# A change to a kernel

A Trainium2 kernel in raw Bass. Each change is traced through the code before it is run; then its result is given, and at the end why.

## The inputs

From the reference program:

~~~python
D_MODEL = 1024
BATCH = 1
SEQ = 512
DEPTH = 2
N_MIXERS = 4
HEAD_DIM = 64
N_HEADS = D_MODEL // HEAD_DIM
SWA_KV_HEADS = 4
SWA_WINDOW = 128
SWA_BLOCK = 128
NSA_KV_GROUPS = 2
NSA_CMP_LEN = 32
NSA_CMP_STRIDE = 16
NSA_SEL_LEN = 64
NSA_TOPK = 8
NSA_WINDOW = 512
NSA_QBLOCK = 64
NSA_FORCE_BONUS = 1.0e4
GLA_HEADS = 4
GLA_DK = D_MODEL // 2
GLA_DV = D_MODEL
GLA_GATE_RANK = 16
GLA_TAU = 16.0
GLA_CHUNK = 64
POOL_WINDOWS = (2, 4, 8, 16)
POOL_GROUP = D_MODEL // 4
MEM_LEN = 256
XATTN_HEADS = 4
FFN_DIM = 2816
DN_ALPHA = (2 * DEPTH) ** 0.25
DN_BETA = (8 * DEPTH) ** -0.25
LN_EPS = 1e-5
NEG_INF = -1e30
SWA_IN = N_HEADS * HEAD_DIM + 2 * SWA_KV_HEADS * HEAD_DIM
NSA_IN = N_HEADS * HEAD_DIM + 6 * NSA_KV_GROUPS * HEAD_DIM + 3 * N_HEADS
GLA_IN = 2 * GLA_DK + 2 * GLA_DV + GLA_GATE_RANK
kernel_name = 'hybrid_interleaved_deepnorm_macaron_block'
~~~

The reference program's inputs, by name, type and shape:

~~~text
x: float32 [1, 512, 1024]
mem: float32 [1, 256, 1024]
ln_g: float32 [2, 4, 1024]
ln_b: float32 [2, 4, 1024]
ffn1_w_gate: float32 [2, 1024, 2816]
ffn1_w_up: float32 [2, 1024, 2816]
ffn1_w_down: float32 [2, 2816, 1024]
ffn2_w_gate: float32 [2, 1024, 2816]
ffn2_w_up: float32 [2, 1024, 2816]
ffn2_w_down: float32 [2, 2816, 1024]
xattn_w_q: float32 [2, 1024, 1024]
xattn_w_kv: float32 [2, 1024, 2048]
xattn_w_o: float32 [2, 1024, 1024]
swa_w_in: float32 [1, 1024, 1536]
swa_sinks: float32 [1, 16]
swa_w_out: float32 [1, 1024, 1024]
nsa_w_in: float32 [1, 1024, 1840]
nsa_cmp_pos: float32 [1, 2, 32, 64]
nsa_cmp_w1: float32 [1, 2, 32, 64, 64]
nsa_cmp_w2: float32 [1, 2, 64, 64]
nsa_w_out: float32 [1, 1024, 1024]
gla_w_in: float32 [0, 1024, 3088]
gla_w_gate2: float32 [0, 16, 512]
gla_b_gate: float32 [0, 512]
gla_norm_g: float32 [0, 256]
gla_w_out: float32 [0, 1024, 1024]
pool_w: float32 [0, 4, 256, 256]
pool_scale: float32 [0, 1024]
~~~

## The kernel

This version passes the check below. Parts that the changes do not touch are left out, as marked.

~~~python
from contextlib import ExitStack
import numpy as np
import concourse.bass as bass
from concourse import mybir
ALU = mybir.AluOpType
ACT = mybir.ActivationFunctionType
AX = mybir.AxisListType
F32 = mybir.dt.float32
F32R = mybir.dt.float32r
I32 = mybir.dt.int32
P = 128
D = 1024
KC = D // P
SEQ = 512
NT = SEQ // P
MEM = 256
DEPTH = 2
HEADS = 16
FFN = 2816
FPARTS = (8, 7, 7)
NPAIR = sum(FPARTS)
NCMP = SEQ // 16 - 1
EPS = 1e-5
ALPHA = (2 * DEPTH) ** 0.25
MASKED = -1.0e34
SLOTS = 4
RAW = 3
# ... lines 28 to 33 stand in the diff
        3: ((1, 3, 1), (1, 4, 1)),
        4: ((1, 5, 1), (1, 6, 1)),
        5: ((1, 8, 2), (1, 10, 2), (1, 12, 2), (1, 14, 2), (1, 7, 1))}
FILL_BANK = (5, 7)
OUT_BANK = (7, 6, 5)
UP_BANK = (2, 3, 4, 5)
FIRST_BANK = (2, 3, 4)
S_BANK = (4, 5, 6)
T_BANK = (2, 3)
O_BANK = (0, 1)
Q_BANK = 7
B_MEAN, B_RSTD, B_SHIFT, B_VAR = 0, 1, 2, 3
def head_pairs(kind):
    if kind == "swa":
        return [(i, i + 4) if e == 0 else (8 + i, 12 + i) for i in range(4) for e in range(2)]
    return [(c, c + 8) for c in range(8)]
def slope(head):
    return float(2.0 ** (-8.0 * (head + 1) / HEADS))
class Stage:
    def __init__(self, kind, layer, ln):
        self.kind, self.layer, self.ln = kind, layer, ln
        self.up, self.out, self.fill = [], [], []
        self.slab, self.fill0, self.sem = {}, 0, {}
        self.keeps = ln in KEEPS
class Unit:
    def __init__(self, n, p, half, br, g, idx, i, width):
        self.n, self.p, self.half, self.br, self.g, self.idx, self.i, self.width = n, p, half, br, g, idx, i, width
class Turn:
    def __init__(self, m, p, br, g, parts, at, need):
        self.m, self.p, self.br, self.g, self.parts, self.at, self.need = m, p, br, g, parts, at, need
class Mixer:
    LAG = 5
    BEHIND = 2
    def __init__(self, kind):
        self.kind, self.pairs = kind, head_pairs(kind)
        self.units, self.turns, self.values, self.base = [], [], [], []
        g = 0
        for p in range(8):
            self.base.append(len(self.units))
            first = len(self.values)
            for br in (("swa",) if kind == "swa" else ("sel", "cmp", "win")):
                n0 = len(self.units)
                if br == "cmp":
                    self.units.append(Unit(n0, p, None, br, None, 0, None, 256))
                    self.turn(p, br, None, [(None, 0)], n0 + self.LAG + 1, n0)
                    self.values.append([self.turns[-1]])
                    continue
                for idx in range(2 * NT):
                    i = NT - 1 - idx // 2
                    width = P * (i + 1 if br != "swa" else min(i + 1, 2))
                    self.units.append(Unit(n0 + idx, p, idx % 2, br, g, idx, i, width))
                for j in (3, 2, 1, 0):
                    need = n0 + 7 - 2 * j
                    whole = len(self.queries(j)) <= 2
                    for parts in ([[(0, j), (1, j)]] if whole else [[(0, j)], [(1, j)]]):
                        late = parts[0][0] if j == 0 and not whole else 0
                        self.turn(p, br, g, parts, need + self.LAG + late, need)
                mine = [t for t in self.turns if t.g == g]
                for tiles in (((3, 2), (1, 0)) if br == "swa" else ((3, 2), (1,), (0,))):
                    self.values.append([t for t in mine if t.parts[0][1] in tiles])
                g += 1
            self.values[first:] = sorted(self.values[first:], key=lambda v: v[-1].at)
# ... lines 96 to 101 left out
        self.after = [v[-1].at + self.BEHIND for v in self.values]
# ... lines 103 to 137 left out
    return ["ks0", "ks1", "q0", "v0", "v1"] if kind == "swa" else ["kc", "vc", "ks", "kw", "q0", "vs", "vw", "gl"]
def plan():
    stages, sizes = [], []
    def slab(n=KC):
        sizes.append(n)
        return len(sizes) - 1
    fills = 0
    for ln in range(NLN):
        layer, which = divmod(ln, 4)
        kind = ("ffn", ("swa", "nsa")[layer % 2], "x", "ffn")[which]
        st = Stage(kind, layer, ln)
        st.fill0 = fills
        if kind == "ffn":
            for nf in FPARTS:
                st.up.append([(slab(), slab()) for _ in range(nf)])
                st.out.append([slab(nf) for _ in range(KC)])
        elif kind == "x":
            st.slab = {f"q{c}": slab() for c in range(KC)}
            st.out.append([slab() for _ in range(KC)])
        else:
            st.slab = {name: slab() for name in kv_order(kind)}
            st.slab.update({f"q{p}": slab() for p in range(1, 8)})
            st.out.append([slab() for _ in range(KC)])
        for lay, c, n in FILL.get(ln, ()):
            st.fill.append((lay, c, [slab() for _ in range(n)]))
        fills += len(st.fill)
        stages.append(st)
    return stages, sizes
def build(nc, io):
    stages, sizes = plan()
    total = len(sizes)
    with ExitStack() as ctx:
        def sb(name, shape, dt=F32):
            return ctx.enter_context(nc.sbuf_tensor(name, shape, dt))
        def sem(name):
            return ctx.enter_context(nc.semaphore(name))
        t = sb("t", [P, KC, SEQ])
        x_hi = sb("x_hi", [P, KC, SEQ], F32R)
        x_lo = sb("x_lo", [P, KC, SEQ], F32R)
        h_hi = sb("h_hi", [P, KC, SEQ], F32R)
        h_lo = sb("h_lo", [P, KC, SEQ], F32R)
        w_raw = sb("w_raw", [P, RAW, SLAB])
        w_hi = sb("w_hi", [P, SLOTS, SLAB], F32R)
        w_lo = sb("w_lo", [P, SLOTS, SLAB], F32R)
        memk = sb("memk", [P, 2, KC, MEM], F32R)
        mv = sb("mv", [P, 4096], F32R)
        with nc.sbuf_tensor("ra", [P, 4096], F32R) as ra:
            pass
        rf = sb("rf", [P, 4096])
        with nc.sbuf_tensor("pt", [P, 4, SEQ], F32R) as pt:
            pass
        pf = sb("pf", [P, 4, SEQ])
        f2 = sb("f2", [P, 4096])
        memv = mv[:].rearrange("p (s i d) -> p s i d", s=2, i=2)
        keys = mv[:].rearrange("p (s g k) -> p s g k", s=2, g=4)
        mem_hi = ra[:, 0:2048].rearrange("p (k m) -> p k m", k=KC)
        mem_lo = ra[:, 2048:4096].rearrange("p (k m) -> p k m", k=KC)
        kcmp = ra[:, 3840:3968].rearrange("p (s g n) -> p s g n", s=2, g=2)
        vcmp = rf[:, 3968:4096]
        gated = [f2[:, 512 * i:512 * (i + 1)] for i in range(2)]
        hidden = [f2[:, 1024 + 512 * i:1536 + 512 * i] for i in range(2)]
# ... lines 199 to 204 stand in the diff
        cw1 = f2[:, 2048:4096].rearrange("p (n l e) -> p n l e", n=2, l=8)
        flat = t[:].rearrange("p k s -> p (k s)")
        prob = [a[:, 1280 * i:1280 * (i + 1)] for a in (flat, rf) for i in range(3)]
        scmp = flat[:, 3840:4096]
        stack = [flat[:, 1280 + 1056 * n:1280 + 1056 * (n + 1)] for n in range(2)]
        probx = [flat[:, 1024 * i:1024 * (i + 1)].rearrange("p (i m) -> p i m", i=NT) for i in range(2)]
        lng = sb("lng", [P, NLN, KC])
        lnb = sb("lnb", [P, NLN, KC])
        ones = sb("ones", [P, P])
        ones8 = sb("ones8", [P, P])
        ident = sb("ident", [P, P])
        sinks = sb("sinks", [P, HEADS])
        nsinks = sb("nsinks", [P, HEADS])
        dist = sb("dist", [P, 896])
        eps = sb("eps", [P, 1])
        gates = sb("gates", [P, NT, 48])
        cw2 = sb("cw2", [P, 192])
        cpos = sb("cpos", [P, 64])
        mlp = sb("mlp", [P, 400])
        small = sb("small", [P, 160])
        dist_i = f2[:, 0:896].bitcast(I32)
        negm, sums, rinv = (small[:, 32 * i:32 * (i + 1)] for i in range(3))
        m8, s8, r8, q8 = (small[:, 96 + 8 * i:104 + 8 * i] for i in range(4))
        msq4, var4, std4, rstd4 = (small[:, 128 + 4 * i:132 + 4 * i] for i in range(4))
        cst = small[:, 148:150]
        scratch1 = small[:, 152:153]
        bsb = [mlp[:, 66 * n:66 * n + 66] for n in range(2)]
        ch1 = [mlp[:, 136 + 64 * n:200 + 64 * n] for n in range(2)]
        hsum = [mlp[:, 264 + 64 * n:328 + 64 * n] for n in range(2)]
        bank = [ctx.enter_context(nc.psum_tensor(f"bank{i}", [P, 512], F32)) for i in range(8)]
        raw_landed = [sem(f"raw_landed{i}") for i in range(RAW)]
        hi_ready = sem("hi_ready")
        lo_ready = sem("lo_ready")
        slab_done = sem("slab_done")
        x_in = [sem(f"x_in{i}") for i in range(4)]
        consts_in = sem("consts_in")
        pool_set = sem("pool_set")
        iota_done = sem("iota_done")
        dist_f = sem("dist_f")
        dist_ready = sem("dist_ready")
        mem_in = sem("mem_in")
        mem_hi_ready = sem("mem_hi_ready")
        mem_lo_ready = sem("mem_lo_ready")
        cmp_in = sem("cmp_in")
        sinks_neg = sem("sinks_neg")
        out_done = sem("out_done")
        root_ready = sem("root_ready")
        base_in = sem("base_in")
        x_full = sem("x_full")
        out_free = sem("out_free")
        shift_ready = sem("shift_ready")
        upre = sem("upre")
        dev = sem("dev")
        sq_ready = sem("sq_ready")
        dsum_ready = sem("dsum_ready")
        qsum_ready = sem("qsum_ready")
        mean_tok = sem("mean_tok")
        mean_rep = sem("mean_rep")
        sq_tok = sem("sq_tok")
        msq_ready = sem("msq_ready")
        stat = sem("stat")
# ... lines 266 to 271 stand in the diff
        out_ready = sem("out_ready")
        fill_hi = sem("fill_hi")
        fill_lo = sem("fill_lo")
        for st in stages:
            if st.kind == "ffn":
                names = ("gated", "hidden", "hhi", "hlo")
            elif st.kind == "x":
                names = ("qhi", "qlo", "s", "nm", "p", "rinv", "pn", "t", "hi", "lo", "pv", "ohi", "olo")
            else:
                names = ("khi", "klo", "vhi", "vlo", "qhi", "qlo", "s", "add", "p", "rinv", "pn", "t", "ta", "td",
                         "pv", "ohi", "olo", "chain")
                if st.kind == "nsa":
                    names += ("stk", "stk2", "c1", "bsb", "hsum", "gelu", "c2", "chi", "clo", "gexp", "gate",
                              "zero", "post")
            st.sem = {k: sem(f"{k}_{st.ln}") for k in names}
        mixers = {k: Mixer(k) for k in ("swa", "nsa")}
        final = stages[-1]
        block = ctx.enter_context(nc.Block())
        def slot(s):
            return s % SLOTS
        def kept(st, j):
            return KC * KEEPS.index(st.ln - 1) + j + 1
        def based(st, j):
            return KC * len([n for n in range(1, st.ln) if n - 1 not in KEEPS]) + j + 1
        def out_reads(st, part, j):
            before = sum(KC * (len(s.out) - 1) + 1 for s in stages[:st.ln])
            return before + KC * part + j + 1
        def prob_at(M, u):
            if M.kind == "swa":
                return 257 * u.i - P * (u.i > 0) + 1
            return P * u.i * (u.i + 1) // 2
        def scores_at(M, u):
            return sS[u.half if M.kind == "swa" else u.n % 3]
        def prob_of(u):
            return prob[(2 * u.g + u.half) % 6]
        @block.sync
        def _(sp):
            rows = {7: 0, 8: 0}
            for s, n in enumerate(sizes):
                if s >= RAW:
                    sp.wait_ge(lo_ready, s - RAW + 1)
                sp.dma_start(w_raw[:, s % RAW, 0:n * P], io["w%d" % n][rows[n], :, :]).then_inc(raw_landed[s % RAW], 16)
                rows[n] += 1
            for j in range(KC):
                sp.wait_ge(out_ready, j + 1)
                sp.dma_start(io["out"][:, j, :], t[:, j, :]).then_inc(out_done, 16)
            sp.wait_ge(out_done, 16 * KC)
        @block.gpsimd
        def _(pool):
            at = [0]
            def feed(upto):
                while at[0] <= min(upto, total - 1):
                    s, n = at[0], sizes[at[0]]
                    pool.wait_ge(hi_ready, s + 1)
                    pool.tensor_tensor(w_lo[:, slot(s), 0:n * P], w_raw[:, s % RAW, 0:n * P],
                                       w_hi[:, slot(s), 0:n * P].bitcast(F32), ALU.subtract).then_inc(lo_ready, 1)
                    at[0] += 1
            pool.memset(ident[:], 0.0).then_inc(pool_set, 1)
            pool.memset(ones[:], 1.0 / D).then_inc(pool_set, 1)
            pool.memset(ones8[:], 8.0 / D).then_inc(pool_set, 1)
            pool.memset(eps[:], EPS).then_inc(pool_set, 1)
            pool.iota(dist_i[:, 0:512], [[1, 512]], base=-384, channel_multiplier=-1).then_inc(iota_done, 1)
# ... lines 334 to 380 left out
            def memory_split(n):
                pool.wait_ge(mem_hi_ready, n)
                pool.tensor_tensor(mem_lo, mem_raw, mem_hi.bitcast(F32), ALU.subtract).then_inc(mem_lo_ready, 1)
# ... lines 384 to 386 left out
                if st.kind == "nsa":
                    pool.wait_ge(slab_done, st.slab[order[0]])
                    pool.memset(kcmp.bitcast(F32), 0.0).then_inc(z["zero"], 1)
                    pool.memset(vcmp, 0.0).then_inc(z["zero"], 1)
                    for n in range(2):
                        pool.memset(hsum[n], 0.0).then_inc(z["zero"], 1)
                    pool.wait_ge(x_ready, KC * (st.ln + 1))
                    pool.memset(pcmp, 0.0).then_inc(z["zero"], 1)
                    pool.wait_ge(cmp_in, 32)
                    for n in range(2):
                        pool.tensor_copy(stack[n][:, 1024:1056], cpos[:, 32 * n:32 * n + 32]).then_inc(z["stk"], 1)
                feed(st.slab["q1"] + 1)
                for n in range(M.n + 1):
                    for p, k in M.q_chunks(n):
                        if k == 6:
                            feed(st.slab[f"q{p}"] + 3 if p < 7 else st.out[0][0] + 2)
                    if n == 0:
                        continue
                    u = M.units[n - 1]
                    pool.wait_ge(z["rinv"], M.reciprocals(u))
                    if u.br == "cmp":
                        pc = pcmp[:, :, 0:64].rearrange("p i (h n) -> p i h n", h=2)
                        r = r8.rearrange("p (i h) -> p i h", h=2)[:, :, :, None].to_broadcast([P, NT, 2, 32])
                        pool.tensor_tensor(pc, pc, r, ALU.mult).then_inc(z["pn"], 1)
                        continue
                    at0 = prob_at(M, u)
                    pr = prob_of(u)[:, at0:at0 + u.width]
                    c = 8 * (u.g % 4) + u.idx
                    if st.kind == "swa":
                        pool.tensor_scalar(pr, pr, rinv[:, c:c + 1], None, ALU.mult).then_inc(z["pn"], 1)
                    else:
                        col = 16 * (1 if u.br == "sel" else 2) + 2 * u.p + u.half
                        pool.tensor_scalar(pr, pr, rinv[:, c:c + 1], gates[:, u.i, col:col + 1], ALU.mult,
                                           ALU.mult).then_inc(z["pn"], 1)
                out_bases(st, z["t"], len(M.turns), 2 if st.kind == "swa" else 3)
            def cross(st):
                z = st.sem
                for h in range(4):
                    feed(st.slab[f"q{2 * h + 4}"] if h < 2 else st.out[0][0] + h - 2)
                    for i in range(NT):
                        if i % 2 == 0:
                            pool.wait_ge(z["rinv"], 2 * h + i // 2 + 1)
                        c = 4 * (h % 4) + i
                        pool.tensor_scalar(probx[h % 2][:, i, :], probx[h % 2][:, i, :], rinv[:, c:c + 1], None,
                                           ALU.mult).then_inc(z["pn"], 1)
                    if h < 2:
                        feed(st.slab["q7"] + h)
                out_bases(st, z["t"], 8)
            def norm(st):
                first = (st.fill[-1][2] if st.fill else st.out[-1])[-1] + 1
                for j in range(KC):
                    feed(first + min(j + 1, 3))
                    pool.wait_ge(x_full, kept(stages[st.ln + 1], j))
                    pool.tensor_tensor(x_lo[:, j, :], t[:, j, :], x_hi[:, j, :].bitcast(F32),
                                       ALU.subtract).then_inc(x_ready, 1)
            for st in stages:
                if st.kind == "ffn":
                    ffn(st)
                elif st.kind == "x":
                    cross(st)
                else:
# ... lines 448 to 453 stand in the diff
            at = [0]
            def feed(upto):
                while at[0] <= min(upto, total - 1):
                    s, n = at[0], sizes[at[0]]
                    act.wait_ge(raw_landed[s % RAW], 16 * (s // RAW + 1))
                    if s >= SLOTS:
                        act.wait_ge(slab_done, s - SLOTS + 1)
                    act.activation(w_hi[:, slot(s), 0:n * P], w_raw[:, s % RAW, 0:n * P], ACT.Copy).then_inc(hi_ready, 1)
                    at[0] += 1
            for n in range(4):
                act.dma_start(t[:, 2 * n:2 * n + 2, :], io["x"][:, 2 * n:2 * n + 2, :]).then_inc(x_in[n], 16)
            act.wait_ge(pool_set, 4)
            act.activation(scratch1, eps[:, 0:1], ACT.Silu).then_inc(root_ready, 1)
            feed(0)
            for k in range(KC):
                act.wait_ge(x_in[k // 2], 16)
                act.activation(x_hi[:, k, :], t[:, k, :], ACT.Copy).then_inc(xhi_ready, 1)
                if k in (0, 1):
                    feed(1 + k)
            act.dma_start(lng[:], io["ln_g"]).then_inc(consts_in, 16)
            act.dma_start(lnb[:], io["ln_b"]).then_inc(consts_in, 16)
            act.dma_start(sinks[:], io["sinks"]).then_inc(consts_in, 16)
            act.dma_start(cw2[:], io["cmp_w2"]).then_inc(consts_in, 16)
            def memory_in():
                act.dma_start(mem_raw, io["mem"]).then_inc(mem_in, 16)
            def memory_round(n):
                act.wait_ge(mem_in, 16 * n)
                act.activation(mem_hi, mem_raw, ACT.Copy).then_inc(mem_hi_ready, 1)
            def ffn(st):
                z = st.sem
                def gate(part, n, pair):
                    s = st.up[part][n][0]
                    feed(s + 3)
                    act.wait_ge(slab_done, s + 1)
                    if pair >= 2:
                        act.wait_ge(z["hidden"], pair - 1)
                    act.activation(gated[pair % 2], bank[UP_BANK[2 * pair % 4]][:], ACT.Silu).then_inc(z["gated"], 1)
                    feed(s + 4)
                def hi(n, pair):
                    act.wait_ge(z["hidden"], pair + 1)
                    act.activation(h_hi[:, n, :], hidden[pair % 2], ACT.Copy).then_inc(z["hhi"], 1)
                pair = 0
                for part, nf in enumerate(FPARTS):
                    for n in range(nf):
                        gate(part, n, pair)
                        if n:
                            hi(n - 1, pair - 1)
                        if st.ln == 0 and pair == 2:
                            memory_in()
                        if st.ln == 0 and pair == 6:
                            memory_round(1)
                        pair += 1
                    hi(nf - 1, pair - 1)
                    for j in range(KC):
                        feed(st.out[part][j] + 3)
                        if part == len(FPARTS) - 1:
                            square_chunk(st, j)
            def square_chunk(st, j):
                n0 = KC * st.ln
                if j == 2:
                    act.activation(scratch1, eps[:, 0:1], ACT.Sqrt).then_inc(root_ready, 1)
                act.wait_ge(dev, n0 + j + 1)
                if j >= 2:
                    act.wait_ge(qsum_ready, 7 * st.ln + max(j - 2, 1))
                act.activation(square[j % 2], t[:, j, :], ACT.Square).then_inc(sq_ready, 1)
            def norm(st):
                n0 = KC * st.ln
                done = [0]
                def fill(upto):
                    while done[0] < min(upto, len(st.fill)):
                        lay, c, ss = st.fill[done[0]]
                        act.wait_ge(slab_done, ss[-1] + 1)
                        b = bank[FILL_BANK[done[0] % 2]]
                        if c < KC:
                            act.activation(memk[:, 0, c:c + len(ss), :].rearrange("p c m -> p (c m)"),
                                           b[:, 0:MEM * len(ss)], ACT.Copy).then_inc(fill_hi, 1)
                        else:
                            f = P * (c - KC)
                            act.activation(memv[:, 0, :, f:f + 256], b[:].rearrange("p (i d) -> p i d", i=2),
                                           ACT.Copy).then_inc(fill_hi, 1)
                        done[0] += 1
                def ahead(m):
                    if m < len(st.fill):
                        feed(st.fill[m][2][-1] + SLOTS)
                feed(st.out[-1][-1] + SLOTS)
                act.wait_ge(mean_tok, st.ln + 1)
# ... lines 540 to 545 stand in the diff
                    act.wait_ge(scaled, n0 + j + 1)
                    b = lnb[:, st.ln, j:j + 1]
                    if st is final:
                        act.activation(t[:, j, :], t[:, j, :], ACT.Identity, bias=b).then_inc(out_ready, 1)
                    else:
                        act.activation(x_hi[:, j, :], t[:, j, :], ACT.Identity, bias=b).then_inc(xhi_ready, 1)
                    if st.keeps:
                        act.activation(t[:, j, :], t[:, j, :], ACT.Identity, bias=b).then_inc(x_full, 1)
                    if j == 0:
                        ahead(1)
                    if j in (1, 3, 5):
                        m = (j + 1) // 2
                        fill(m + 1)
                        if m >= 2:
                            ahead(m)
                for m in range(len(st.fill)):
                    fill(m + 1)
                    ahead(m)
            def out_squares(st, load=None):
                for j in range(KC):
                    feed(st.out[0][j] + 3)
                    square_chunk(st, j)
                    if j == 3 and load:
                        memory_round(load)
            def turned(st, M, n):
                z = st.sem
                for tn in M.turns:
                    if tn.at == n and M.on_act(tn.m):
                        w = M.turn_width(tn)
                        act.wait_ge(z["t"], tn.m + 1)
                        if tn.m >= 4:
                            act.wait_ge(z["pv"], M.value_of(tn.m - 4) + 1)
                        act.activation(pf[:, tn.m % 4, 0:w], bank[T_BANK[tn.m % 2]][:, 0:w], ACT.Copy).then_inc(z["ta"], 1)
            def q_round(st, M, p, b):
                z = st.sem
                for half in range(2):
                    r = slice(64 * half, 64 * half + 64)
                    dst = (h_hi, h_lo)[half]
                    act.activation(dst[r, 6 + p % 2, :], b[r, :], ACT.Copy,
                                   scale=0.125 / slope(M.pairs[p][half])).then_inc(z["qhi"], 1)
            def keys_round(st, g, b):
                r = slice(64 * (g % 2), 64 * (g % 2) + 64)
                for copy in range(2):
                    act.activation(keys[64 * copy:64 * copy + 64, 0, g, :], b[r, :], ACT.Copy).then_inc(st.sem["khi"], 1)
            def mixer(st):
                z, M = st.sem, mixers[st.kind]
                sl = st.slab
                if st.kind == "swa":
                    feed(sl["v1"])
                    for c in range(2):
                        act.wait_ge(slab_done, sl[f"ks{c}"] + 1)
                        for half in range(2):
                            keys_round(st, 2 * c + half, bank[FIRST_BANK[c]])
                    act.wait_ge(slab_done, sl["q0"] + 1)
                    q_round(st, M, 0, bank[FIRST_BANK[2]])
                    feed(sl["q1"])
                    act.wait_ge(slab_done, sl["v1"] + 1)
                    act.activation(vals[:, :, 0:2, :].rearrange("p b i d -> p i b d"),
                                   bank[5][:].rearrange("p (i b d) -> p i b d", i=2, b=2), ACT.Copy).then_inc(z["vhi"], 1)
                    feed(sl["q2"] + 1)
                else:
                    feed(sl["q0"] - 1)
                    for n, name in enumerate(("kc", "vc")):
                        act.wait_ge(slab_done, sl[name] + 1)
                        for g in range(2):
                            act.activation(stack[n][0:64, 512 * g:512 * g + 512],
                                           bank[FIRST_BANK[n]][64 * g:64 * g + 64, :], ACT.Copy).then_inc(z["stk2"], 1)
# ... lines 613 to 621 left out
                    for n in range(2):
                        act.wait_ge(z["c1"], n + 1)
                        act.activation(bsb[n][0:64, :], bank[(3, 5)[n]][64:128, 0:66], ACT.Copy).then_inc(z["bsb"], 1)
# ... lines 625 to 629 left out
                    act.activation(kcmp[:, 0, :, 0:NCMP],
                                   bank[4][:, 0:64].rearrange("p (g n) -> p g n", g=2)[:, :, 0:NCMP],
                                   ACT.Copy).then_inc(z["chi"], 1)
                    act.wait_ge(z["c2"], 2)
                    for g in range(2):
                        r = slice(32 * g, 32 * g + 32)
                        act.activation(vcmp[r, 64 * g:64 * g + 64], bank[6][r, 0:64], ACT.Copy).then_inc(z["chi"], 1)
# ... lines 637 to 640 left out
                for n in range(M.end):
# ... lines 642 to 648 left out
                    if p is not None:
                        act.wait_ge(slab_done, sl[f"q{p}"] + 1)
                        q_round(st, M, p, bank[Q_BANK])
                    for p in range(8):
                        v = M.last_value(p)
                        if M.after[v] + 1 == n:
                            act.wait_ge(z["pv"], v + 1)
                            act.activation(h_hi[:, p, :], bank[O_BANK[p % 2]][:], ACT.Copy).then_inc(z["ohi"], 1)
                memory_in()
                out_squares(st, 2 if st.kind == "swa" else 3)
            def values_nsa(st, i):
# ... lines 660 to 665 left out
                act.activation(vals[:, :, i, :], src[:, 0:256].rearrange("p (b d) -> p b d", b=2),
                               ACT.Copy).then_inc(z["vhi"], 1)
# ... lines 668 to 687 left out
            def cross(st):
                z, sl = st.sem, st.slab
                def q_copy(c):
# ... lines 691 to 694 left out
                    act.activation(h_hi[:, 4 + 2 * (h % 2) + f, :], b[:], ACT.Copy, scale=1 / 16).then_inc(z["qhi"], 1)
                def turned(h, j):
# ... lines 697 to 699 left out
                    act.activation(pt[:, j, :], bank[T_BANK[j]][:], ACT.Copy).then_inc(z["hi"], 1)
                for c in range(3):
                    q_copy(c)
                for h in range(4):
# ... lines 704 to 723 left out
                    for f in range(2):
                        act.wait_ge(z["pv"], 2 * h + f + 1)
                        act.activation(h_hi[:, 2 * h + f, :], bank[O_BANK[f]][:], ACT.Copy).then_inc(z["ohi"], 1)
                out_squares(st)
            for st in stages:
# ... lines 729 to 735 left out
                if st.ln == 1:
                    act.dma_start(cpos[:], io["cmp_pos"]).then_inc(cmp_in, 16)
                    act.wait_ge(mem_lo_ready, 2)
                    act.dma_start(f2[:, 2048:4096], io["cmp_w1"]).then_inc(cmp_in, 16)
        @block.vector
        def _(dve):
# ... lines 742 to 745 left out
            for k in range(KC):
                dve.wait_ge(xhi_ready, k + 1)
                dve.tensor_tensor(x_lo[:, k, :], t[:, k, :], x_hi[:, k, :].bitcast(F32),
                                  ALU.subtract).then_inc(x_ready, 1)
            def out_chunk(st, part, j):
                b = bank[OUT_BANK[j % 3]]
                n0 = KC * st.ln
                parts = len(st.out)
                last = part == parts - 1
                tj = t[:, j, :]
                if part == 0 and st.ln - 1 in KEEPS:
                    dve.wait_ge(x_full, kept(st, j))
                elif part == 0 and st.ln:
                    dve.wait_ge(base_in, based(st, j))
                if not last:
                    dve.wait_ge(slab_done, st.out[part][j] + 1)
                    if part == 0:
                        dve.scalar_tensor_tensor(out=tj, in0=tj, scalar=ALPHA, in1=b[:], op0=ALU.mult,
                                                 op1=ALU.add).then_inc(out_free, 1)
                    else:
                        dve.wait_ge(out_free, out_reads(st, part - 1, j))
                        dve.tensor_tensor(tj, tj, b[:], ALU.add).then_inc(out_free, 1)
                    return
                if part:
                    dve.wait_ge(out_free, out_reads(st, part - 1, j))
                if j == 0:
                    dve.wait_ge(slab_done, st.out[part][0] + 1)
                    if part == 0:
                        dve.scalar_tensor_tensor(out=tj, in0=tj, scalar=ALPHA, in1=b[:], op0=ALU.mult,
                                                 op1=ALU.add).then_inc(out_free, 1)
                    else:
                        dve.tensor_tensor(tj, tj, b[:], ALU.add).then_inc(out_free, 1)
                    dve.wait_ge(shift_ready, st.ln + 1)
                    dve.tensor_tensor(tj, tj, bank[B_SHIFT][:], ALU.subtract).then_inc(dev, 1)
                    return
                if part == 0:
                    dve.scalar_tensor_tensor(out=tj, in0=tj, scalar=ALPHA, in1=bank[B_SHIFT][:], op0=ALU.mult,
                                             op1=ALU.subtract).then_inc(upre, 1)
                else:
                    dve.tensor_tensor(tj, tj, bank[B_SHIFT][:], ALU.subtract).then_inc(upre, 1)
                if j > 1:
                    square_sum(st, j - 1)
                dve.wait_ge(slab_done, st.out[part][j] + 1)
                dve.wait_ge(upre, 7 * st.ln + j)
                dve.tensor_tensor(tj, tj, b[:], ALU.add).then_inc(dev, 1)
                dve.wait_ge(dev, n0 + j + 1)
                sofar = bank[B_MEAN][:]
                if j == 1:
                    dve.tensor_tensor(sofar, t[:, 0, :], tj, ALU.add).then_inc(dsum_ready, 1)
                else:
                    dve.wait_ge(dsum_ready, 7 * st.ln + j - 1)
                    dve.tensor_tensor(sofar if j < KC - 1 else dsum, sofar, tj, ALU.add).then_inc(dsum_ready, 1)
            def square_sum(st, j):
                dve.wait_ge(sq_ready, KC * st.ln + j + 1)
                sofar = bank[B_RSTD][:]
                if j == 1:
                    dve.tensor_tensor(sofar, square[0], square[1], ALU.add).then_inc(qsum_ready, 1)
                else:
                    dve.wait_ge(qsum_ready, 7 * st.ln + j - 1)
                    dve.tensor_tensor(sofar if j < KC - 1 else qsum, sofar, square[j % 2], ALU.add).then_inc(qsum_ready, 1)
            def norm(st):
                n0 = KC * st.ln
                square_sum(st, KC - 1)
                dve.wait_ge(sq_tok, st.ln + 1)
                dve.wait_ge(msq_ready, st.ln + 1)
                dve.tensor_tensor(var4, bank[B_VAR][:, 0:4], msq4, ALU.subtract).then_inc(stat, 1)
                dve.wait_ge(std_ready, st.ln + 1)
                dve.reciprocal(rstd4, std4).then_inc(stat, 1)
# ... lines 814 to 820 stand in the diff
                    dve.wait_ge(xhi_ready, KC * (st.ln + 1) + j + 1)
                    dve.wait_ge(scaled, n0 + j + 1)
                    dve.scalar_tensor_tensor(out=x_lo[:, j, :], in0=t[:, j, :], scalar=lnb[:, st.ln, j:j + 1],
                                             in1=x_hi[:, j, :].bitcast(F32), op0=ALU.add,
                                             op1=ALU.subtract).then_inc(x_ready, 1)
                done = [0]
                def fill(upto):
                    while done[0] < min(upto, len(st.fill)):
                        lay, c, ss = st.fill[done[0]]
                        dve.wait_ge(fill_hi, st.fill0 + done[0] + 1)
                        b = bank[FILL_BANK[done[0] % 2]]
                        if c < KC:
                            dst = memk[:, :, c:c + len(ss), :].rearrange("p s c m -> p s (c m)")
                            dve.tensor_tensor(dst[:, 1, :], b[:, 0:MEM * len(ss)], dst[:, 0, :].bitcast(F32),
                                              ALU.subtract).then_inc(fill_lo, 1)
                        else:
                            f = P * (c - KC)
                            dve.tensor_tensor(memv[:, 1, :, f:f + 256], b[:].rearrange("p (i d) -> p i d", i=2),
                                              memv[:, 0, :, f:f + 256].bitcast(F32), ALU.subtract).then_inc(fill_lo, 1)
                        done[0] += 1
                if st.ln == 0:
                    dve.wait_ge(consts_in, 64)
                dve.wait_ge(mean_rep, st.ln + 1)
                centre(0)
                fill(1)
                dve.wait_ge(rstd_rep, st.ln + 1)
                for j in range(KC):
# ... lines 848 to 854 stand in the diff
                if st is not final and not st.keeps:
                    lo(KC - 1)
                fill(len(st.fill))
            def ffn(st):
                z = st.sem
                def hid(part, n, pair):
                    dve.wait_ge(z["gated"], pair + 1)
                    dve.wait_ge(slab_done, st.up[part][n][1] + 1)
                    if pair >= 2:
                        dve.wait_ge(z["hhi"], pair - 1)
                        dve.wait_ge(z["hlo"], pair - 1)
                    dve.scalar_tensor_tensor(out=hidden[pair % 2], in0=gated[pair % 2], scalar=0.5,
                                             in1=bank[UP_BANK[(2 * pair + 1) % 4]][:], op0=ALU.mult,
                                             op1=ALU.mult).then_inc(z["hidden"], 1)
                def lo(n, pair):
                    dve.wait_ge(z["hhi"], pair + 1)
                    dve.tensor_tensor(h_lo[:, n, :], hidden[pair % 2], h_hi[:, n, :].bitcast(F32),
                                      ALU.subtract).then_inc(z["hlo"], 1)
                pair = 0
                for part, nf in enumerate(FPARTS):
                    for n in range(nf):
                        hid(part, n, pair)
                        if n:
                            lo(n - 1, pair - 1)
                        pair += 1
                    lo(nf - 1, pair - 1)
                    for j in range(KC):
                        out_chunk(st, part, j)
            def q_rest(st, M, p, b):
                z = st.sem
                for half in range(2):
                    r, other = slice(64 * half, 64 * half + 64), slice(64 - 64 * half, 128 - 64 * half)
                    dst = (h_hi, h_lo)[half]
                    dve.wait_ge(z["qhi"], 2 * p + half + 1)
                    dve.scalar_tensor_tensor(out=dst[other, 6 + p % 2, :], in0=b[r, :],
                                             scalar=0.125 / slope(M.pairs[p][half]),
                                             in1=dst[r, 6 + p % 2, :].bitcast(F32), op0=ALU.mult,
                                             op1=ALU.subtract).then_inc(z["qlo"], 1)
            def keys_rest(st, g, b):
                r = slice(64 * (g % 2), 64 * (g % 2) + 64)
                dve.wait_ge(st.sem["khi"], 2 * g + 2)
                for copy in range(2):
                    dve.tensor_tensor(keys[64 * copy:64 * copy + 64, 1, g, :], b[r, :],
                                      keys[r, 0, g, :].bitcast(F32), ALU.subtract).then_inc(st.sem["klo"], 1)
            def mixer(st):
                z, M = st.sem, mixers[st.kind]
                chain = [0]
                def link(ins):
                    chain[0] += 1
                    ins.then_inc(z["chain"], 1)
                    dve.wait_ge(z["chain"], chain[0])
                if st.kind == "swa":
                    for g in range(4):
                        keys_rest(st, g, bank[FIRST_BANK[g // 2]])
                    q_rest(st, M, 0, bank[FIRST_BANK[2]])
                    dve.wait_ge(slab_done, st.slab["v1"] + 1)
                    dve.tensor_copy(vals[:, :, 2:4, :].rearrange("p b i d -> p i b d"),
                                    bank[6][:].rearrange("p (i b d) -> p i b d", i=2, b=2)).then_inc(z["vlo"], 1)
                else:
                    for n in range(2):
                        dve.wait_ge(z["stk2"], 2 * n + 2)
# ... lines 916 to 933 left out
                    dve.tensor_tensor(kcmp[:, 1, :, 0:NCMP],
                                      bank[4][:, 0:64].rearrange("p (g n) -> p g n", g=2)[:, :, 0:NCMP],
                                      kcmp[:, 0, :, 0:NCMP].bitcast(F32), ALU.subtract).then_inc(z["clo"], 1)
# ... lines 937 to 961 left out
                def biased(u):
                    dve.wait_ge(z["s"], u.n + 1)
                    src = bank[S_BANK[u.n % 3]]
                    if u.br == "cmp":
# ... lines 966 to 975 left out
                        dve.tensor_tensor(s3, s3, m8[:, :, None].to_broadcast([P, 8, 32]),
                                          ALU.subtract).then_inc(z["add"], 1)
# ... lines 978 to 996 left out
                for n in range(M.end):
# ... lines 998 to 1009 left out
                    if p is not None:
                        q_rest(st, M, p, bank[Q_BANK])
                    for p in range(8):
                        if M.after[M.last_value(p)] + 1 == n:
                            dve.wait_ge(z["ohi"], p + 1)
                            dve.tensor_tensor(h_lo[:, p, :], bank[O_BANK[p % 2]][:],
                                              h_hi[:, p, :].bitcast(F32), ALU.subtract).then_inc(z["olo"], 1)
                for j in range(KC):
                    out_chunk(st, 0, j)
            def cross(st):
                z = st.sem
                def q_rest_x(c):
# ... lines 1022 to 1025 left out
                    dve.scalar_tensor_tensor(out=h_lo[:, at, :], in0=b[:], scalar=1 / 16, in1=h_hi[:, at, :].bitcast(F32),
                                             op0=ALU.mult, op1=ALU.subtract).then_inc(z["qlo"], 1)
                for c in range(3):
                    q_rest_x(c)
                for h in range(4):
# ... lines 1031 to 1040 left out
                    for j in range(2):
                        dve.wait_ge(z["hi"], 2 * h + j + 1)
                        dve.tensor_tensor(pt[:, 2 + j, :], bank[T_BANK[j]][:], pt[:, j, :].bitcast(F32),
                                          ALU.subtract).then_inc(z["lo"], 1)
                    if h < 2:
                        q_rest_x(2 * h + 4)
                    for f in range(2):
                        dve.wait_ge(z["ohi"], 2 * h + f + 1)
                        dve.tensor_tensor(h_lo[:, 2 * h + f, :], bank[O_BANK[f]][:],
                                          h_hi[:, 2 * h + f, :].bitcast(F32), ALU.subtract).then_inc(z["olo"], 1)
# ... lines 1051 to 1061 left out
        def _(pe):
# ... lines 1063 to 1126 left out
            def out_slab(st, part, j, chunks):
# ... lines 1128 to 1131 left out
                for k in chunks:
                    if k == 0 and j >= 3:
# ... lines 1134 to 1137 left out
                        else:
                            pe.wait_ge(dev, KC * st.ln + j - 2)
# ... lines 1140 to 1144 left out
            def fill_slabs(st, m, chunks=range(KC)):
# ... lines 1146 to 1149 left out
                elif m == 0:
                    pe.wait_ge(mem_lo_ready, 1 if st.ln == 0 else 3 if st.ln == 5 else 2)
                    pe.wait_ge(dev, KC * st.ln + 6)
                elif chunks[0] == 0:
                    pe.wait_ge(dev, KC * st.ln + 7)
# ... lines 1155 to 1166 left out
            def norm(st):
# ... lines 1168 to 1179 left out
                pe.matmul(bank[B_MEAN][:], ones[:], dsum, start=True, stop=True).then_inc(mean_rep, 1)
# ... lines 1181 to 1489 left out
    for ln in range(NLN):
# ... lines 1491 to 1508 left out
    after = np.concatenate([pos[:, :, 1:], np.zeros_like(pos[:, :, :1])], 2)
# ... lines 1510 to 1532 left out
~~~

## The check

Each version is built for the chip and then run in the instruction-level simulator with its race detector on. The run must end, and the outputs must be finite and agree with the reference within bounds. A version can fail by a data race, a semaphore race, a deadlock, NaN or inf, wrong values, a read of memory that it has not written, or a refusal by the build. The simulator fills memory that was never written with NaN and refuses most reads of bytes that still belong to an earlier tile.

## Change 1, to the kernel above

~~~diff
--- before.py
+++ after.py
@@ -28,6 +28,7 @@
 SLAB = KC * P
 NLN = 4 * DEPTH
 KEEPS = (2, 3, 6)
+LAST = (5, 6, 7)
 FILL = {0: ((0, 0, 1), (0, 1, 1), (0, 2, 2), (0, 4, 2), (0, 6, 1)),
         1: ((0, 7, 1), (0, 8, 2), (0, 10, 2), (0, 12, 2), (0, 14, 2)),
         2: ((1, 0, 1), (1, 1, 1), (1, 2, 1)),
@@ -199,6 +200,7 @@
         dsum, qsum = f2[:, 0:512], f2[:, 512:1024]
         square = [f2[:, 1024 + 512 * i:1536 + 512 * i] for i in range(2)]
         mem_raw = f2[:, 2048:4096].rearrange("p (k m) -> p k m", k=KC)
+        mean_sb = f2[:, 1024:1536]
         sS = [f2[:, 512 * i:512 * (i + 1)] for i in range(3)]
         pcmp = f2[:, 1536:2048].rearrange("p (i n) -> p i n", i=NT)
         vals = f2[:, 2048:3072].rearrange("p (b i d) -> p b i d", b=2, i=NT)
@@ -266,6 +268,8 @@
         std_ready = sem("std_ready")
         rstd_rep = sem("rstd_rep")
         cent = sem("cent")
+        mean_here = sem("mean_here")
+        cent_pool = sem("cent_pool")
         scaled = sem("scaled")
         xhi_ready = sem("xhi_ready")
         x_ready = sem("x_ready")
@@ -448,6 +452,11 @@
                     mixer(st)
                 if st.keeps:
                     norm(st)
+                if st is final:
+                    pool.wait_ge(mean_here, 1)
+                    for j in LAST:
+                        pool.wait_ge(dev, KC * st.ln + j + 1)
+                        pool.tensor_tensor(t[:, j, :], t[:, j, :], mean_sb, ALU.subtract).then_inc(cent_pool, 1)
                 feed((st.fill[-1][2] if st.fill else st.out[-1])[-1] + SLOTS)
         @block.scalar
         def _(act):
@@ -540,6 +549,9 @@
                 act.activation(msq4, bank[B_SHIFT][:, 0:4], ACT.Square).then_inc(msq_ready, 1)
                 act.wait_ge(stat, 2 * st.ln + 1)
                 act.activation(std4, var4, ACT.Sqrt, bias=eps[:, 0:1]).then_inc(std_ready, 1)
+                if st is final:
+                    act.wait_ge(mean_rep, st.ln + 1)
+                    act.activation(mean_sb, bank[B_MEAN][:], ACT.Copy).then_inc(mean_here, 1)
                 fill(1)
                 ahead(0)
                 for j in range(KC):
@@ -814,7 +826,10 @@
                 def centre(j):
                     dve.tensor_tensor(t[:, j, :], t[:, j, :], bank[B_MEAN][:], ALU.subtract).then_inc(cent, 1)
                 def scale(j):
-                    dve.wait_ge(cent, n0 + j + 1)
+                    if st is final and j in LAST:
+                        dve.wait_ge(cent_pool, LAST.index(j) + 1)
+                    else:
+                        dve.wait_ge(cent, n0 + j + 1)
                     dve.scalar_tensor_tensor(out=t[:, j, :], in0=t[:, j, :], scalar=lng[:, st.ln, j:j + 1],
                                              in1=bank[B_RSTD][:], op0=ALU.mult, op1=ALU.mult).then_inc(scaled, 1)
                 def lo(j):
@@ -848,7 +863,7 @@
                     scale(j)
                     if j and st is not final and not st.keeps:
                         lo(j - 1)
-                    if j + 1 < KC:
+                    if j + 1 < KC and not (st is final and j + 1 in LAST):
                         centre(j + 1)
                     if j in (2, 4, 6):
                         fill(j // 2 + 1)
~~~

### Trace

1. The hunks, in order.
- `LAST = (5, 6, 7)`: a new constant, the chunk indices of `t`.
- `mean_sb = f2[:, 1024:1536]`: a new SBUF view, 512 fp32 columns. These are the same bytes as `square[0]` (`1024 + 512 * 0` to `1536`), `hidden[0]` and `sS[2]`.
- Two new semaphores, `mean_here` and `cent_pool`.
- GpSimd, final stage: waits `mean_here >= 1`, then for j = 5, 6, 7 waits `dev >= KC * ln + j + 1`, subtracts `mean_sb` from `t[:, j, :]` in place, and increments `cent_pool`.
- ScalarE `norm`, final stage: waits `mean_rep >= ln + 1`, copies `bank[B_MEAN]` (bank 0) to `mean_sb`, and increments `mean_here`.
- VectorE `scale(j)`: for j in LAST of the final stage it waits on `cent_pool` in place of `cent`.
- VectorE loop: `centre(5)`, `centre(6)` and `centre(7)` are skipped in the final stage.

2. Numbers. `NLN = 8`, so the final stage has ln = 7 and `divmod(7, 4) = (1, 3)`, kind "ffn". `n0 = 56`. `FILL` has no key 7, so `fill` and `ahead` do nothing there. 7 is not in `KEEPS`, so GpSimd's `norm` is not called for it. The two semaphores are small growth, and no new SBUF or PSUM tensor is allocated.

3. Operand legality. The GpSimd `tensor_tensor` has `t` and `f2`, both SBUF fp32 [128, 512]. It touches no PSUM, which is the reason for the copy. The ScalarE Copy reads PSUM and writes SBUF fp32, both legal for that engine.

4. Semaphore counts. `cent` reaches 56 after ln 0 to 6. In ln 7, `centre(0)` gives 57, and the loop adds `centre(1)` to `centre(4)` for 58 to 61. `scale(0..4)` waits for 57 to 61, and each is met. `scale(5)`, `scale(6)` and `scale(7)` wait for `cent_pool` 1, 2 and 3, one increment per GpSimd instruction. `scaled` still gets eight increments. `mean_here` has one increment and one wait. GpSimd's `dev` waits are 62, 63 and 64, and `out_chunk` for the last part increments `dev` once per j, ending at 64. The counts close.

5. Deadlock? ScalarE reaches the new wait `mean_rep >= 8` after `stat >= 15` and the Sqrt. TensorE posts `mean_rep` from `pe.matmul(bank[B_MEAN][:], ones[:], dsum, ...)`. The waits in front of it are left out. The passing VectorE code already waits for `std_ready` and later for `mean_rep`. A cycle needs `mean_rep` to depend on ScalarE work after the Sqrt, which in ln 7 is only the new Copy and the Identity activations behind `scaled`, and those come after `mean_rep` themselves. GpSimd has fed its slabs before this block only if `ffn` did so, and that function is left out. The slabs of `st.out[-1]` are needed for `dev`, and the trailing `feed` is placed after the new block. Whether `ffn` feeds through the last slab cannot be read from the printed lines. No cycle appears in what is printed.

6. Do earlier users of `mean_sb`'s bytes finish before the Copy? `square[0]` is written by ScalarE `square_chunk` for j = 6, last. It is read by VectorE `square_sum(st, 6)`, and that instruction increments `qsum_ready`. `square_sum(st, 7)` waits `qsum_ready >= 7 * 7 + 6 = 55`, which is the completion of that read. The `var4` subtraction comes later on VectorE and increments `stat` to 15, and ScalarE waits `stat >= 15` before the Sqrt and the Copy. The read of `square[0]` is therefore complete before the overwrite. The same chain covers ScalarE's own write of `square[0]`, through `sq_ready`. `hidden[0]` was finished before the last out part began. This overlap is closed by `act.wait_ge(stat, 2 * st.ln + 1)`.

7. GpSimd's in-place write of `t[:, j, :]`. The earlier readers are ScalarE's Square (done before `qsum`, hence before `stat` 15) and VectorE's running `dsum` add (done before the `mean_rep` matmul, which consumes `dsum`). Both precede the Copy, and `pool.wait_ge(mean_here, 1)` follows it. The later reader `scale(j)` waits on `cent_pool`. The three GpSimd instructions write disjoint chunks and share only the read of `mean_sb`. Values: the same mean is subtracted once per chunk, so the arithmetic is unchanged.

8. Bank 0, writer side. The Copy waits `mean_rep >= 8`, attached to the matmul that writes bank 0, so the write is complete. VectorE's earlier use of bank 0 as `sofar` ends with the add into `dsum`, before that matmul. No later writer of bank 0 is printed for the final stage.

9. Bank 0, the other reader. Does anything keep ScalarE's Copy apart from VectorE's `centre`?
- VectorE `norm`: `dve.wait_ge(std_ready, 8)`, reciprocal, `dve.wait_ge(mean_rep, 8)`, `centre(0)` reading `bank[B_MEAN][:]`, then `dve.wait_ge(rstd_rep, 8)`, then `scale(0)`, `centre(1)`, and so on to `centre(4)`.
- ScalarE: the Sqrt increments `std_ready` to 8, then `act.wait_ge(mean_rep, 8)`, then the Copy reads `bank[B_MEAN][:]`, all 128 partitions and all 512 columns.
- Both streams are released by the same two events. VectorE never waits on `mean_here`. Its first wait that depends on the Copy is `cent_pool >= 1` in `scale(5)`, after `centre(0..4)`. ScalarE never waits on `cent` before the Copy; its first wait on VectorE's later work is `scaled >= 57`, after the Copy.
- `centre(0)` follows `std_ready` by one four-element reciprocal, and the Copy follows the Sqrt directly. The two whole-bank reads are unordered and start close together. For `centre(1..4)`, `rstd_rep` comes from TensorE after the reciprocal, and no printed line ties it to the Copy.
- The Trainium skill, "PSUM — Partial Sum Buffer", states that two engines on one bank and quadrant at once raise `PSUM_COLLISION`, a ScalarE read against a VectorE read included, and that colliding readers mostly get wrong data. Both accesses cover all four quadrants of bank 0.

Before the change, in the printed lines of `norm`, ScalarE read only `bank[B_SHIFT]` (bank 2), and VectorE's use of bank 3 followed `msq_ready`. The new Copy makes bank 0 shared between two engines with no semaphore between them. This is a PSUM bank conflict.

10. Neighbours and removed waits. The Copy sits between the Sqrt (writes `std4`) and the Identity activations on `t`, with no shared bytes. The skipped `centre(5..7)` calls carry no waits of their own. The `out` DMAs still wait on `out_ready`, which follows `scaled`.

11. Forecast. The counts close, the SBUF alias is ordered, and the values are right in exact sequence. The fault is step 9: ScalarE's Copy of bank 0 and VectorE's `centre(0)` have no ordering on any schedule, and the hardware rule covers read against read. The build should accept the kernel, and the run should stop on a PSUM bank conflict in the final norm. The remaining doubt is whether the detector counts two reads, and the unseen GpSimd feed of step 5.

Verdict before the run: it fails with a data race (chance of passing: 30 in 100).

### Result

The version failed with a data race.

~~~text
PsumBankConflict: PSUM bank conflict (core 0): Activation READ(bank0) and the earlier DVE READ(bank0) both use PSUM bank 0, partitions 0-31, and nothing orders them: the earlier instruction is DVE instruction #1474 and engine Activation is only synchronized with DVE instructions through #1472.
Prior Instruction I-8510 : DVE TensorTensor wait:S[mean_rep]>=8 out=[dt.float32@t_set:[[4096, 128], [1, 512]]] in=[dt.float32@t_set:[[4096, 128], [1, 512]], dt.float32@bank0_set:[[512, 128], [1, 512]]] op=AluOpType.subtract  update:S[cent]++1
Current Instruction I-5177 : ACT Activation wait:S[mean_rep]>=8 out=[dt.float32@f2_set+1024:[[4096, 128], [1, 512]]] in=[dt.float32@bank0_set:[[512, 128], [1, 512]], 0, 1, 0] func=ActivationFunctionType.Copy  update:S[mean_here]++1
  Fil
~~~

## Trying a fix

Step 9 found this: Activation I-5177 is the Copy into `mean_sb`, DVE I-8510 (#1474) is `centre(0)`, both released by `mean_rep` >= 8, with Activation synchronized only through #1472. The message is cut at "Fil". A VectorE wait on `mean_here` orders all five centres; `cent` >= 57 would cover only one.

~~~diff
--- before.py
+++ after.py
@@ -857,4 +857,6 @@
                     dve.wait_ge(consts_in, 64)
                 dve.wait_ge(mean_rep, st.ln + 1)
+                if st is final:
+                    dve.wait_ge(mean_here, 1)
                 centre(0)
                 fill(1)
~~~

`mean_here` is incremented by the Copy itself, so its bank 0 read ends before `centre(0)` to `centre(4)` start. The Copy needs `stat` >= 15 and `mean_rep` >= 8, both produced before the new wait, so no cycle arises. GpSimd's updates of chunks 5 to 7 are ordered by `mean_here` and `cent_pool`. The remaining risk is a second fault in those updates, or in left-out TensorE lines, that the first one hid. Chance of passing: 91 in 100.

The patched version passed the check.

The run confirms that `mean_here` orders the Copy before `centre(0)` to `centre(4)`, and no hidden second fault showed (not run on a chip). The patch cures the fault and keeps the whole change. It gives up VectorE's freedom to run `centre(0)` before the Copy. Another place to mend is ScalarE: the Copy could wait for `cent` to reach 61, after `centre(4)`, which would hold back GpSimd's three chunks.

## Why change 1 failed

The rule comes from the Trainium skill, "PSUM — Partial Sum Buffer": two engines on one bank and quadrant at once collide, reads against reads included. Before the change, no printed ScalarE line read bank 0 during `norm`, so VectorE's wait on the matmul's semaphore was enough. By that page a chip would be harmed too: overlapping reads raise `PSUM_COLLISION` and mostly return wrong data (not run on a chip).

The trace in hindsight. Step 9 decided it, and it holds. Its remark that ScalarE reads only `bank[B_SHIFT]` in `norm` fits the final stage; in stages with fills the printed `fill` also reads banks 5 and 7, never bank 0. The result settles the doubt in step 11: the detector counts two reads. Step 5 rested on left-out lines, TensorE's waits before the `mean_rep` matmul and GpSimd's `ffn` feed. The patched version keeps the GpSimd block in the same place and its run ended, so no deadlock arises there in the simulator. Step 7 assumed an unseen wait on `dsum_ready` before that matmul, and so did step 8. The second exposure in step 9, `centre(1..4)` against the Copy, was not reported. The patched version closes it with the same wait that holds back `centre(0)`.

To carry over. When a change adds a second engine that reads or writes a PSUM bank, check that semaphore waits order it against every access of the other engines to that bank and quadrant, before and after it. Both engines waiting on the producer's semaphore does not order them against each other.
